# A change to a kernel

A Trainium2 kernel in Tile. Each change is traced through the code before it is run; then its result is given, and at the end why.

## The inputs

From the reference program:

~~~python
D_MODEL = 1024
BATCH = 1
SEQ = 1024
DEPTH = 1
D_CONV = D_MODEL
CONV_A_WIDTH = 3
EXPAND = 2
D_INNER = EXPAND * D_MODEL
HEAD_DIM = 64
N_HEADS = D_INNER // HEAD_DIM
N_GROUPS = 4
D_STATE = 128
SSD_CONV_WIDTH = 4
CHUNK = 128
D_XBC = D_INNER + 2 * N_GROUPS * D_STATE
D_FF = 2816
FFN_CONV_WIDTH = 3
N_IN = 2 * D_MODEL + 3 * D_CONV + D_INNER + D_XBC + N_HEADS
EPS = 1e-5
DT_MIN = 1e-3
DT_MAX = 1e-1
kernel_name = "hybrid_shortconv_ssd_gated_merge_convffn"
_drawn_inputs = setup_inputs
def setup_inputs(seed: int = 0) -> dict:
    key = jax.random.key(seed)
    ks = jax.random.split(key, 24)
    f32 = jnp.float32
    def nrm(k, shape, scale):
        return jax.random.normal(k, shape, f32) * scale
    dt0 = jnp.exp(jax.random.uniform(ks[9], (DEPTH, N_HEADS), f32)
                  * (np.log(DT_MAX) - np.log(DT_MIN)) + np.log(DT_MIN))
    dt_bias = dt0 + jnp.log(-jnp.expm1(-dt0))
    return {
        "x": nrm(ks[0], (BATCH, SEQ, D_MODEL), 1.0),
        "norm_mix_w": 1.0 + nrm(ks[1], (DEPTH, D_MODEL), 0.02),
        "w_in": nrm(ks[2], (DEPTH, D_MODEL, N_IN), D_MODEL ** -0.5),
        "conv_a_w": nrm(ks[3], (DEPTH, CONV_A_WIDTH, D_CONV), CONV_A_WIDTH ** -0.5),
        "w_a_out": nrm(ks[4], (DEPTH, D_CONV, D_MODEL), D_CONV ** -0.5),
        "ssd_conv_w": nrm(ks[5], (DEPTH, SSD_CONV_WIDTH, D_XBC), SSD_CONV_WIDTH ** -0.5),
        "ssd_conv_b": nrm(ks[6], (DEPTH, D_XBC), 0.02),
        "dt_bias": dt_bias,
        "a_log": jnp.log(jax.random.uniform(ks[7], (DEPTH, N_HEADS), f32, 1.0, 16.0)),
        "d_skip": 1.0 + nrm(ks[8], (DEPTH, N_HEADS), 0.02),
        "ssd_norm_w": 1.0 + nrm(ks[10], (DEPTH, D_INNER), 0.02),
        "w_s_out": nrm(ks[11], (DEPTH, D_INNER, D_MODEL), D_INNER ** -0.5),
        "w_o": nrm(ks[12], (DEPTH, D_MODEL, D_MODEL), D_MODEL ** -0.5),
        "norm_ffn_w": 1.0 + nrm(ks[13], (DEPTH, D_MODEL), 0.02),
        "w_up": nrm(ks[14], (DEPTH, D_MODEL, 2 * D_FF), D_MODEL ** -0.5),
        "ffn_conv_w": nrm(ks[15], (DEPTH, FFN_CONV_WIDTH, D_FF), FFN_CONV_WIDTH ** -0.5),
        "ffn_conv_b": nrm(ks[16], (DEPTH, D_FF), 0.02),
        "w_down": nrm(ks[17], (DEPTH, D_FF, D_MODEL), D_FF ** -0.5),
        "final_norm_w": 1.0 + nrm(ks[18], (D_MODEL,), 0.02),
    }
def setup_inputs(seed=0):
    import zlib
    import numpy as np
    out = dict(_drawn_inputs(seed))
    spreads = {}
    factors = {'ssd_conv_b': 4.161,
     'd_skip': 8.0,
     'ssd_norm_w': 5.981,
     'norm_ffn_w': 4.302,
     'ffn_conv_b': 6.617,
     'final_norm_w': 2.902}
    for name, (base, spread) in spreads.items():
        noise = np.random.default_rng([zlib.crc32(name.encode()), seed]).standard_normal(out[name].shape)
        drawn = base * np.exp(spread * noise) if base else spread * noise
        out[name] = __import__('jax').numpy.asarray(drawn.astype(out[name].dtype))
    for name, factor in factors.items():
        out[name] = (out[name] * factor).astype(out[name].dtype)
    return out
~~~

## The kernel

This version passes the check below. Parts that the changes do not touch are left out, as marked.

~~~python
from contextlib import ExitStack
import concourse.bass as bass
import concourse.tile as tile
from concourse import mybir
from concourse._compat import with_exitstack
from concourse.masks import make_identity
F32 = mybir.dt.float32
F32R = mybir.dt.float32r
AF = mybir.ActivationFunctionType
ALU = mybir.AluOpType
PSUM = bass.MemoryType.PSUM
DRAM = bass.MemoryType.DRAM
P = 128
SEQ = 1024
DM = 1024
HALF = 512
NK = DM // P
NG = 4
NH = 32
HG = NH // NG
HD = 64
DFF = 2816
NFF = DFF // P
KF = NFF // 2
NCH = SEQ // P
EPS = 1e-5
GA, GS, BA, CA, VA, ZZ, XB, BB, CB = 0, 8, 16, 24, 32, 40, 56, 72, 76
NIN = 80 * P
NRAW, NW, NWX, NBIG, NB4, NC2, NT2, NROW = 3, 11, 4, 14, 3, 6, 3, 6
LO_DVE = ("t1", "b22")
NWAT = 1
BEFORE = (
    ("xb", 16), ("z", 0), ("xb", 18), ("z", 2), ("xb", 20), ("xb", 22), ("xb", 0), ("xb", 2),
)
BESIDE = (
    ("xb", 4), ("z", 4), ("xb", 6), ("z", 6), ("ca", 0), ("ca", 1), ("ba", 0),
    ("xb", 8), ("z", 8), ("xb", 10), ("z", 10), ("ca", 2), ("ca", 3), ("ba", 2),
    ("xb", 12), ("z", 12), ("xb", 14), ("z", 14), ("ca", 4), ("ca", 5), ("ba", 4),
    ("ca", 6), ("ca", 7), ("ba", 6), ("gs", 0), ("gs", 2), ("gs", 4), ("gs", 6), ("ga", 6),
)
D0, DSTEP = 11, 6
STAGES = LOAD_M, LOAD_IN, DECAY, TRANS, LOAD_Z, DIAG, SQUARES, NORM = -9, -8, -6, -4, -3, 0, 3, 6
AHEAD = 300
LATE, LATE4, FIN4 = 2, 4, 2
def f32(ap):
    return ap.bitcast(F32)
@with_exitstack
def tile_block(
    ctx: ExitStack,
    tc: tile.TileContext,
    x: bass.AP,
# ... lines 52 to 71 left out
):
    nc = tc.nc
    pe, dve, act, pool, sp = nc.tensor, nc.vector, nc.scalar, nc.gpsimd, nc.sync
    def mkpool(name, bufs, **kw):
        return ctx.enter_context(tc.tile_pool(name=name, bufs=bufs, **kw))
    cst = mkpool("cst", 1)
    wp = mkpool("wp", 1)
    big = mkpool("big", 1)
    scr = mkpool("scr", 1)
# ... lines 81 to 83 left out
    scm = mixer.enter_context(tc.tile_pool(name="scm", bufs=1))
    cur = {"b4": scm, "n": NB4}
    def big_tile(name, dt=F32, shape=(P, 4, HALF)):
        return big.tile(list(shape), dt, tag="big", name=name, bufs=NBIG)
    def s4(name):
        return scr.tile([P, SEQ + 4], F32, tag="s4", name=name, bufs=3)
    def b4(name, shape=(P, SEQ)):
        return cur["b4"].tile(list(shape), F32, tag="b4", name=name, bufs=cur["n"])
    def extra_tile(name, dt=F32, shape=(P, 4, HALF)):
        return cur["x"].tile(list(shape), dt, tag="x", name=name, bufs=4)
    def c2(name, dt=F32):
        return scr.tile([P, HALF], dt, tag="c2", name=name, bufs=NC2)
    def t2(name):
        return scr.tile([P, HALF], F32, tag="t2", name=name, bufs=NT2)
    def w2(name, tag="w", dt=F32R):
        return wp.tile([P, HALF], dt, tag=tag, name=name, bufs=NW if tag == "w" else NWX)
    def row(name, w=2 * P):
        return cur["row"].tile([P, w], F32, tag="row", name=name, bufs=NROW)
    def tiny(name, w=1):
        return scr.tile([P, w], F32, tag="tiny", name=name, bufs=12)
    def mm_tile(name):
        return psm.tile([P, HALF], F32, tag="mm", name=name)
    def sd_tile(name):
        return psm.tile([P, HALF], F32, tag="sd", name=name)
    def const(shape, name, src=None):
        t = cst.tile(shape, F32, name=name)
        if src is not None:
            sp.dma_start(t, src)
        return t
    def split(v, hi, lo, eng=None):
        act.copy(hi, v)
        (eng or pool).tensor_tensor(lo, v, f32(hi), op=ALU.subtract)
    def wsplit(v, name, eng=None, tag="w"):
        hi, lo = w2(f"h_{name}", tag), w2(f"l_{name}", tag)
        split(v, hi, lo, eng)
        return hi, lo
    def load(src, name, pool=None):
        raw = (pool or wp).tile([P, 1024], F32, tag="raw", name=f"raw_{name}", bufs=2 if pool else NRAW)
        sp.dma_start(raw, src)
        return raw
    ident = const([P, P], "ident")
    make_identity(nc, ident)
    nhalf = const([P, 1], "nhalf")
    dve.memset(nhalf, -0.5)
    epsc = const([P, 1], "epsc")
    dve.memset(epsc, EPS)
    pows = []
    def rms_rows(src, wb, name, dst, junk=None):
        ss = tiny(f"ss_{name}")
        act.activation(dst if junk is None else junk, src, AF.Square, accum_out=ss)
        rs = tiny(f"rs_{name}")
        dve.tensor_scalar(rs, ss, 1.0 / DM, EPS, op0=ALU.mult, op1=ALU.add)
        r = tiny(f"r_{name}")
        pows.append(pool.tensor_tensor(r, rs, nhalf, op=ALU.pow))
        dve.scalar_tensor_tensor(dst, src, r, wb, op0=ALU.mult, op1=ALU.mult)
    def transposed(v, name, f=sd_tile):
        pts = []
        for q in range(2):
            pt = (sd_tile, f)[q](f"pt{q}_{name}")
            for k in range(4):
                kk = 4 * q + k
                pe.transpose(pt[:, k * P : (k + 1) * P], v[:, kk * P : (kk + 1) * P], ident)
            pts.append(pt.rearrange("p (k t) -> p k t", k=4))
        return pts
    COMBOS = ("a11", "a12", "a22", "s1", "s2", "s3", "s4")
    def operand(name, first=True):
        names = COMBOS[:2] if first else COMBOS[2:]
        return {
            c: (big_tile(f"{name}{c}h", F32R), big_tile(f"{name}{c}l", F32R)) for c in names
        }
    def fill_first(A, v, t, name):
        ts = slice(t * P, (t + 1) * P)
        for pt, c in zip(transposed(v, name), ("a11", "a12")):
            split(pt, A[c][0][:, :, ts], A[c][1][:, :, ts], dve)
    def fill_second(A, vts, name):
        pts, sls, sm = [], [], []
        for v, t in vts:
            pts.append(transposed(v, f"{name}{t}", mm_tile))
            sls.append(slice(t * P, (t + 1) * P))
        def piece(nm, i, f):
            return f(f"{nm}_{name}{vts[i][1]}").rearrange("p (k t) -> p k t", k=4)
        def wx(nm):
            return w2(nm, "wx", F32)
        def put(c, i, val, eng=dve):
            split(val, A[c][0][:, :, sls[i]], A[c][1][:, :, sls[i]], eng)
        def whole(c, i, f):
            o = piece(c, i, f)
            hi, lo = (f32(t[:, :, sls[i]]) for t in A[c])
            pool.tensor_tensor(o, hi, lo, op=ALU.add)
            return o
        both = range(len(vts))
        a11 = [whole("a11", i, c2) for i in both]
        s1 = [piece("s1", i, c2) for i in both]
        for i in both:
            act.copy(s1[i], pts[i][1])
            dve.tensor_tensor(s1[i], s1[i], pts[i][0], op=ALU.add)
            put("s1", i, s1[i])
        s3 = [piece("s3", i, wx) for i in both]
        for i in both:
            dve.tensor_tensor(s1[i], s1[i], a11[i], op=ALU.subtract)
            put("s2", i, s1[i])
            dve.tensor_tensor(s3[i], a11[i], pts[i][0], op=ALU.subtract)
        a12 = [whole("a12", i, wx) for i in both]
        for i in both:
            put("s3", i, s3[i], pool)
            put("a22", i, pts[i][1])
        for i in both:
            dve.tensor_tensor(a12[i], a12[i], s1[i], op=ALU.subtract)
            put("s4", i, a12[i])
    def product(ps, c, w, start=True, stop=True):
        hi, lo = (t.rearrange("p (k c) -> p k c", k=4) for t in w)
        n = 0
        for wt, ct in ((hi, c[0]), (hi, c[1]), (lo, c[0])):
            for k in range(4):
                pe.matmul(
                    ps, wt[:, k, :], ct[:, k, :],
                    start=(start and n == 0), stop=(stop and n == 11),
                )
                n += 1
    class Pair:
        def __init__(self, A, src1, src2, name, pool=None):
            self.A, self.src2, self.name = A, src2, name
            self.r1 = load(src1, f"1{name}", pool)
        def prod(self, c, v, nm, f=mm_tile):
            name = self.name
            ps = f(f"p{nm}{name}")
            eng = dve if nm in LO_DVE else pool
            tag = "wx" if nm in ("t4", "b22") else "w"
            product(ps, self.A[c], wsplit(v, f"{nm}{name}", eng, tag))
            tick()
            return ps
        def first(self, d1, late=False):
            self.d1 = d1
            p = self.prod("a11", self.r1[:, :HALF], "b11")
            self.m1 = c2(f"m1{self.name}")
            act.copy(self.m1, p)
            p = self.prod("a12", self.r1[:, HALF:], "b21")
            dve.tensor_tensor(d1[:, :HALF], self.m1, p, op=ALU.add)
            if not late:
                self.operands()
        def operands(self):
            name, b11 = self.name, self.r1[:, :HALF]
            self.r2 = load(self.src2, f"2{name}")
            self.t1, self.t2 = t2(f"t1{name}"), t2(f"t2{name}")
            pool.tensor_tensor(self.t1, self.r2[:, :HALF], b11, op=ALU.subtract)
            pool.tensor_tensor(self.t2, self.r2[:, HALF:], self.t1, op=ALU.subtract)
        def second(self, d2):
            name, m1, d1 = self.name, self.m1, self.d1
            b21, t1, tb = self.r1[:, HALF:], self.t1, self.t2
            b12, b22 = self.r2[:, :HALF], self.r2[:, HALF:]
            p5 = self.prod("s1", t1, "t1", sd_tile)
            p = self.prod("s2", tb, "t2")
            u2 = c2(f"u2{name}")
            dve.tensor_tensor(u2, m1, p, op=ALU.add)
            t3 = t2(f"t3{name}")
            pool.tensor_tensor(t3, b22, b12, op=ALU.subtract)
            p = self.prod("s3", t3, "t3")
            u3 = c2(f"u3{name}")
            dve.tensor_tensor(u3, u2, p, op=ALU.add)
            dve.tensor_tensor(u2, u2, p5, op=ALU.add)
            dve.tensor_tensor(d2[:, HALF:], u3, p5, op=ALU.add)
            pool.tensor_tensor(tb, tb, b21, op=ALU.subtract)
            p = self.prod("a22", tb, "t4", sd_tile)
            dve.tensor_tensor(d1[:, HALF:], u3, p, op=ALU.subtract)
            p = self.prod("s4", b22, "b22", sd_tile)
            dve.tensor_tensor(d2[:, :HALF], u2, p, op=ALU.add)
    def pair(A, src1, src2, name, d1, d2):
        p = Pair(A, src1, src2, name)
        p.first(d1)
        p.second(d2)
    slots, clock = {}, [None]
    def tick():
        if clock[0] is not None:
            clock[0] += 1
            for f in slots.pop(clock[0], ()):
                f()
    xd_ = [dram.tile([P, 10, SEQ], F32, name=f"ssd_in{g}") for g in range(NG)]
    tad = dram.tile([P, NK, SEQ], F32, name="tad")
    gad = dram.tile([P, NK, SEQ], F32, name="gad")
    gsd = dram.tile([P, NK, SEQ], F32, name="gsd")
    mad = dram.tile([P, NK, SEQ], F32, name="mad")
    acd = dram.tile([2, P, P], F32, name="acd")
    yd, rd = {}, {}
    for g in range(NG):
        for hf in range(2):
            yd[g, hf] = dram.tile([P, 4, HALF], F32, name=f"yd{g}{hf}")
            rd[g, hf] = dram.tile([HALF], F32, name=f"rd{g}{hf}")
    ead = dram.tile([2, P, P], F32, name="ead")
    ced = dram.tile([P, 2], F32, name="ced")
    hd = dram.tile([NCH, P, DM], F32, name="hd")
    gd = dram.tile([NFF, P, SEQ], F32, name="gd")
    s3d = dram.tile([KF, P, HALF], F32, name="s3d")
    s21d = dram.tile([KF, P, SEQ], F32, name="s21d")
    s4d = dram.tile([KF, P, HALF], F32, name="s4d")
    td = dram.tile([KF, 4, P, HALF], F32, name="td")
    halves = [slice(0, HALF), slice(HALF, SEQ)]
    QT = 2 * P
    zeros = const([P, 4], "zeros")
    dve.memset(zeros, 0.0)
    nw = s4("nw_mix")[:, :DM]
    xs = []
    for t in range(0, NCH, 2):
        xt = big_tile(f"x{t}", shape=(P, 2, DM))
        for i in range(2):
            sp.dma_start(xt[:, i, :], x[(t + i) * P : (t + i + 1) * P, :])
            xs.append(xt[:, i, :])
            if t + i == NWAT:
                sp.dma_start(nw, norm_mix_w.unsqueeze(0).to_broadcast([P, DM]))
    U = operand("u")
    def u_norm(t):
        rms_rows(xs[t], nw, f"x{t}", xs[t], s4(f"sq{t}")[:, :DM])
    for t in range(4):
        u_norm(t)
        fill_first(U, xs[t], t, f"u{t}")
    rows_ = ExitStack()
    tk = scm.tile([P, 3, 2, 4, NH], F32, name="tk")
    cdb = scm.tile([P, 4, NH, 2], F32, name="cdb")
    tri = scm.tile([P, P], F32, name="tri")
# ... lines 302 to 304 left out
        pattern=[[1, P]], channel_multiplier=-1,
    )
    cur["row"] = rows_.enter_context(tc.tile_pool(name="rowp", bufs=1))
    dt_ps = sd_tile("ps_dt")[:, :QT]
    dt_n = 0
    def dt_weights(v, nm):
        res = []
        for k in range(0, 4, 2):
            hi, lo = (
                w2(f"wdt{nm}{k}{s}")[:, : 2 * 224].rearrange("p (k c) -> p k c", k=2)
                for s in "hl"
            )
            for t in (hi, lo):
                dve.tensor_copy(
                    t, zeros[:, :2].unsqueeze(2).to_broadcast([P, 2, 224])
                )
            split(v[:, k : k + 2, :], hi[:, :, 96:128], lo[:, :, 96:128], dve)
            res.append((hi, lo))
        return res
    def dt_add(w, c, qs):
        nonlocal dt_n
        for q in qs:
            ts = slice((q % 2) * QT, (q % 2 + 1) * QT)
            for wi, ci in ((0, 0), (0, 1), (1, 0)):
                for k in range(4):
                    pe.matmul(
                        dt_ps, w[k // 2][wi][:, k % 2, 96 - 32 * q : 224 - 32 * q],
                        U[c][ci][:, k, ts], start=(dt_n == 0), stop=(dt_n == 95),
                    )
                    dt_n += 1
    wdt = row("wdt").rearrange("p (k c) -> p k c", k=NK)
    sp.dma_start(wdt, w_dt)
    dt1 = dt_weights(wdt[:, :4, :], "1")
    dt_add(dt1, "a11", (0, 1))
    dt2 = dt_weights(wdt[:, 4:, :], "2")
    dt_add(dt2, "a12", (0, 1))
    wdf = row("wdf").rearrange("p (k c) -> p k c", k=NK)[:, :4, :]
    pool.tensor_tensor(wdf, wdt[:, 4:, :], wdt[:, :4, :], op=ALU.subtract)
    head = []
    U.update(operand("u", False))
    for j in range(0, 4, 2):
        for t in (4 + j, 5 + j):
            u_norm(t)
        fill_second(U, [(xs[t], t - 4) for t in (4 + j, 5 + j)], "u")
        p = Pair(U, w_in[GA + j], w_in[GA + j + 1], f"g{GA + j}", cur["row"])
        p.first(b4(f"gt{j}"), True)
        head.append(p)
    p = Pair(U, w_in[GA + 4], w_in[GA + 5], f"g{GA + 4}")
    p.first(s4("gt4")[:, :SEQ], True)
    head.append(p)
    head[0].operands()
    dt_add(dt1, "s1", (2, 3))
    dt3 = dt_weights(wdf, "3")
# ... lines 358 to 362 left out
    act.activation(nega, nega, AF.Exp)
    dve.tensor_scalar(nega, nega, -1.0, None, op0=ALU.mult)
    caw = const([P, NK, 3], "caw", conv_a_w)
    fcw = const([P, NFF, 3], "fcw", ffn_conv_w)
# ... lines 367 to 370 left out
    dve.memset(ones, 1.0)
    def decays(ps):
        zt = row("zt")
        dve.tensor_scalar(zt, ps, dtb, None, op0=ALU.add)
        ee = row("ee")
        act.activation(ee, zt, AF.Abs)
        act.activation(ee, ee, AF.Exp, scale=-1.0)
        s1 = row("s1")
        dve.tensor_scalar(s1, ee, 2.0, None, op0=ALU.add)
        dve.reciprocal(s1, s1)
        dve.tensor_tensor(s1, ee, s1, op=ALU.mult)
        s2 = ee
        dve.tensor_tensor(s2, s1, s1, op=ALU.mult)
        pp = row("pp")
        dve.tensor_scalar(pp, s2, 1.0 / 15, None, op0=ALU.mult)
        for k in (13, 11, 9, 7, 5, 3):
            dve.scalar_tensor_tensor(pp, pp, 1.0 / k, s2, op0=ALU.add, op1=ALU.mult)
        dve.scalar_tensor_tensor(pp, pp, 1.0, s1, op0=ALU.add, op1=ALU.mult)
        dve.tensor_scalar(zt, zt, 0.0, None, op0=ALU.max)
        dtv = s1
        dve.scalar_tensor_tensor(dtv, pp, 2.0, zt, op0=ALU.mult, op1=ALU.add)
        la = zt
        dve.tensor_scalar(la, dtv, nega, None, op0=ALU.mult)
        ac = s2
        for c in range(2):
            cs = slice(c * P, (c + 1) * P)
            dve.tensor_tensor_scan(
                ac[:, cs], ones, la[:, cs], 0.0, op0=ALU.mult, op1=ALU.add
            )
        na = pp
        dve.tensor_scalar(na, ac, -1.0, None, op0=ALU.mult)
        for c in range(2):
            sp.dma_start(acd[c], na[:, c * P : (c + 1) * P])
        ac3 = ac.rearrange("h (c l) -> h c l", c=2)
        ea = row("ea")
        act.activation(ea, ac, AF.Exp)
        for c in range(2):
            sp.dma_start(ead[c], ea[:, c * P : (c + 1) * P])
        dd = la
        dve.tensor_tensor(
            dd.rearrange("h (c l) -> h c l", c=2),
            ac3[:, :, P - 1 : P].to_broadcast([P, 2, P]), ac3, op=ALU.subtract,
        )
        act.activation(dd, dd, AF.Exp)
# ... lines 415 to 418 left out
        sp.dma_start(
            cdb.rearrange("p q h c -> p (q h c)"),
            ced.rearrange("q c -> (q c)").unsqueeze(0).to_broadcast([P, 2 * P]),
        )
        tkf = tk.rearrange("p a c q h -> p (a c q h)")
        for b, arrs in enumerate(((ac, dtv), (dd,))):
            w = len(arrs) * QT
            pt = sd_tile(f"tkp{b}")[:, :w]
            for a, arr in enumerate(arrs):
                for c in range(2):
# ... lines 429 to 431 left out
    def ssd_slot(t):
        return (t // 4, t % 4) if t < 16 else ((t - 16) % 4, 4 + (t - 16) // 4)
    def taps(cv, ci, w, b):
        n = w.shape[1]
        act.activation(
            cv, ci[:, n - 1 : n - 1 + SEQ], AF.Identity, scale=w[:, n - 1 : n], bias=b
        )
        for j in range(n - 1):
            dve.scalar_tensor_tensor(
                cv, ci[:, j : j + SEQ], w[:, j : j + 1], cv, op0=ALU.mult, op1=ALU.add
            )
    def conv4(ci, t):
        cv = b4(f"cv{t}")
        taps(cv, ci, scw[:, t, :], scb[:, t : t + 1])
        act.activation(cv, cv, AF.Silu)
        g, slot = ssd_slot(t)
        act.dma_start(xd_[g][:, slot, :], cv)
    def xbc_pair(t):
        cis = [s4(f"xbc{t + i}") for i in range(2)]
        for ci in cis:
            pool.memset(ci[:, 0:3], 0.0)
        d = [ci[:, 3 : 3 + SEQ] for ci in cis]
        pair(U, w_in[XB + t], w_in[XB + t + 1], f"xb{t}", *d)
        for i in range(2):
            conv4(cis[i], t + i)
    def z_pair(t):
        zs = [b4(f"z{t + i}") for i in range(2)]
        pair(U, w_in[ZZ + t], w_in[ZZ + t + 1], f"z{t}", *zs)
        for i, z in enumerate(zs):
            act.activation(z, z, AF.Silu)
            act.dma_start(xd_[(t + i) // 4][:, 6 + (t + i) % 4, :], z)
    taken = {}
    def ca_pair(i):
        cc = b4(f"cc{i}")
        pr = s4(f"pr{i}")
        pool.memset(pr[:, 0:2], 0.0)
        pv = pr[:, 2 : 2 + SEQ]
        pair(U, w_in[CA + i], w_in[VA + i], f"cv{i}", cc, pv)
        dve.tensor_tensor(pv, pv, cc, op=ALU.mult)
        dve.tensor_scalar(cc, pv, caw[:, i, 2:3], None, op0=ALU.mult)
        for j in range(2):
            dve.scalar_tensor_tensor(
                cc, pr[:, j : j + SEQ], caw[:, i, j : j + 1], cc, op0=ALU.mult, op1=ALU.add
            )
        taken[i] = cc
    def ba_pair(i0):
        bs = [s4(f"ba{i0 + i}")[:, :SEQ] for i in range(2)]
        pair(U, w_in[BA + i0], w_in[BA + i0 + 1], f"ba{i0}", *bs)
        for i in range(2):
            cc = taken.pop(i0 + i)
            dve.tensor_tensor(cc, cc, bs[i], op=ALU.mult)
            sp.dma_start(tad[:, i0 + i, :], cc)
    def gate_pair(b, dst, j):
        gt = [b4(f"gt{b + j + i}") for i in range(2)]
        pair(U, w_in[b + j], w_in[b + j + 1], f"g{b + j}", *gt)
        gates_done(gt, dst, j)
    def gates_done(gts, dst, j):
        for i, gt in enumerate(gts):
            act.activation(gt, gt, AF.Tanh, scale=0.5)
            act.dma_start(dst[:, j + i, :], gt)
# ... lines 492 to 495 left out
        p.second(d2)
        gates_done((p.d1, d2), gad, 2 * i)
    decays(dt_ps)
    rows_.close()
    ssp = mixer.enter_context(tc.tile_pool(name="ssp", bufs=1))
    def heads(t):
        return t.rearrange("p (h d) -> p h d", h=HG)
    def tiles(t):
        return t.rearrange("p (j l) -> p j l", j=4)
    states, stats = {}, {}
    def ssd_chunk(s):
        g, c = divmod(s, NCH)
        nm = f"{g}_{c}"
        q, cc = c // 2, c % 2
        hsl = slice(g * HG, (g + 1) * HG)
        ts = slice(c * P, (c + 1) * P)
        hts = slice((c % 4) * P, (c % 4 + 1) * P)
        hq = slice(q * NH + g * HG, q * NH + (g + 1) * HG)
        m = ssp.tile([P, HG, P], F32, tag="m", name=f"m{nm}", bufs=2)
        act.dma_start(m, acd[cc, hq].unsqueeze(0).to_broadcast([P, HG, P]))
        yield
        inp = ssp.tile([P, 6, P], F32, tag="in", name=f"in{nm}", bufs=2)
        sp.dma_start(inp, xd_[g][:, 0:6, ts])
        xt, bt, ct = inp[:, 0:4, :], inp[:, 4, :], inp[:, 5, :]
        yield
        for h in range(HG):
            a = tk[:, 0, cc, q, g * HG + h : g * HG + h + 1]
            act.activation(m[:, h, :], m[:, h, :], AF.Relu, bias=a)
        act.activation(m, m, AF.Exp, scale=-1.0)
        yield
        px = sd_tile(f"px{nm}")
        for j in range(4):
            pe.transpose(px[:, j * P : (j + 1) * P], xt[:, j, :], ident)
        pb = sd_tile(f"pb{nm}")[:, :P]
        pe.transpose(pb, bt, ident)
        pc = sd_tile(f"pc{nm}")[:, :P]
        pe.matmul(pc, bt, ct, start=True, stop=True)
        xd = c2(f"xd{nm}")
        dve.tensor_tensor(
            heads(xd), heads(px),
            tk[:, 1, cc, q, hsl].unsqueeze(2).to_broadcast([P, HG, HD]), op=ALU.mult,
        )
        xe = c2(f"xe{nm}")
        for h in range(HG):
            hc = slice(h * HD, (h + 1) * HD)
            act.activation(
                xe[:, hc], px[:, hc], AF.Copy,
                scale=tk[:, 2, cc, q, g * HG + h : g * HG + h + 1],
            )
        pool.tensor_tensor(
            xt, xt, dsk[:, 4 * g : 4 * g + 4].unsqueeze(2).to_broadcast([P, 4, P]), op=ALU.mult,
        )
        bk = ssp.tile([P, P], F32, tag="bk", name=f"bk{nm}", bufs=1)
        act.copy(bk, pb)
        cb = ssp.tile([P, P], F32, tag="cb", name=f"cb{nm}", bufs=1)
        dve.tensor_tensor(cb, pc, tri, op=ALU.mult)
        dve.tensor_tensor(m, m, cb.unsqueeze(1).to_broadcast([P, HG, P]), op=ALU.mult)
        yield
        eb = c2(f"eb{nm}")
        if c > 0:
            for i in range(2):
                act.dma_start(
                    tiles(eb)[i * HD : (i + 1) * HD],
                    ead[cc, hq.start + i : hq.stop : 2].unsqueeze(0).to_broadcast([HD, 4, P]),
                )
        zt = ssp.tile([P, 4, P], F32, tag="z", name=f"zt{nm}", bufs=1)
        act.dma_start(zt, xd_[g][:, 6:10, ts])
        yield
        st = states.get(g)
        pd = sd_tile(f"pd{nm}")
        for h in range(HG):
            i, j = h % 2, h // 2
            pe.matmul(
                pd[i * HD : (i + 1) * HD, j * P : (j + 1) * P],
                xd[:, h * HD : (h + 1) * HD], m[:, h, :], start=True, stop=True,
            )
        if st is not None:
            po = sd_tile(f"po{nm}")
            for j in range(4):
                pe.matmul(
                    po[:, j * P : (j + 1) * P], st[:, j * P : (j + 1) * P], ct,
                    start=True, stop=True,
                )
        if c < NCH - 1:
            pst = sd_tile(f"pst{nm}")
            pe.matmul(pst, bk, xe, start=True, stop=True)
        if st is not None and c < NCH - 1:
            pool.tensor_tensor(
                heads(st), heads(st),
                cdb[:, q, hsl, cc : cc + 1].to_broadcast([P, HG, HD]), op=ALU.mult,
            )
        dve.tensor_tensor(xt, xt, tiles(pd), op=ALU.add)
        if st is not None:
            dve.tensor_tensor(eb, po, eb, op=ALU.mult)
            pool.tensor_tensor(xt, xt, tiles(eb), op=ALU.add)
        if c < NCH - 1:
            if st is None:
                st = ssp.tile([P, HALF], F32, tag="st", name=f"st{g}", bufs=1)
                act.copy(st, pst)
                states[g] = st
            else:
                dve.tensor_tensor(st, st, pst, op=ALU.add)
        dve.tensor_tensor(xt, xt, zt, op=ALU.mult)
        yield
        sq = eb
        act.activation(sq, xt.rearrange("p j l -> p (j l)"), AF.Square)
        act.dma_start(yd[g, c // 4][:, :, hts], xt)
        dve.tensor_tensor(sq[:, : 2 * P], sq[:, : 2 * P], sq[:, 2 * P :], op=ALU.add)
        sums = ssp.tile([P, P], F32, tag="ss", name=f"ss{nm}", bufs=1)
        dve.tensor_tensor(sums, sq[:, :P], sq[:, P : 2 * P], op=ALU.add)
        yield
        pn = sd_tile(f"pn{nm}")[:, :1]
        pe.matmul(pn, sums, ones[:, :1], start=True, stop=True)
        rs = tiny(f"yss{nm}")
        dve.tensor_scalar(rs, pn, 1.0 / HALF, EPS, op0=ALU.mult, op1=ALU.add)
        if c % 4 == 0:
            stats[g, c // 4] = tiny(f"yr{nm}", 4)
        r = stats[g, c // 4]
        pool.tensor_tensor(r[:, c % 4 : c % 4 + 1], rs, nhalf, op=ALU.pow)
        if c % 4 == 3:
            sp.dma_start(rd[g, c // 4].rearrange("(c p) -> p c", c=4), r)
        yield
    def at(n, f):
        slots.setdefault(n, []).append(f)
    NS = NG * NCH
    for s in range(NS):
        d = D0 + DSTEP * s
        ch = ssd_chunk(s)
        for o in STAGES:
            at(d + o, lambda ch=ch: next(ch))
    def run(kind, i):
        if kind == "xb":
            xbc_pair(i)
        elif kind == "z":
            z_pair(i)
        elif kind == "ca":
            ca_pair(i)
        elif kind == "ba":
            ba_pair(i)
        else:
            gate_pair(*((GA, gad) if kind == "ga" else (GS, gsd)), i)
    for item in BEFORE:
        run(*item)
# ... lines 639 to 641 left out
    while slots:
        tick()
    clock[0] = None
    mixer.close()
    late = ExitStack()
    cur["x"] = late.enter_context(tc.tile_pool(name="scx", bufs=1))
    def sub(o, p, q, eng=dve):
        eng.tensor_tensor(o, p, q, op=ALU.subtract)
    def add(o, p, q, eng=dve):
        eng.tensor_tensor(o, p, q, op=ALU.add)
    def w_sums(k):
        r, r2 = (s4(f"wd{f}{k}")[:, :SEQ] for f in range(2))
        for f, t in enumerate((r, r2)):
            sp.dma_start(t, w_down[f * KF + k])
        b11, b12 = (r[:, h] for h in halves)
        b21, b22 = (r2[:, h] for h in halves)
        sub(b11, b12, b11)
        sub(b12, b22, b12, pool)
        sub(b22, b22, b11)
        sub(b21, b22, b21, pool)
        for i, t in enumerate((b11, b22, b12, b21)):
            sp.dma_start(td[k, i], t)
    def ta_half(hf, res):
        for q in range(2):
            new = extra_tile if hf and q else big_tile
            hi, lo = new(f"tah{hf}{q}", F32R), new(f"tal{hf}{q}", F32R)
            res.append((hi, lo))
            for k in range(0, 4, 2):
                raw = load(
                    tad[:, 4 * q + k : 4 * q + k + 2, hf * HALF : (hf + 1) * HALF],
                    f"ta{hf}{q}{k}",
                ).rearrange("p (k t) -> p k t", k=2)
                split(raw, hi[:, k : k + 2, :], lo[:, k : k + 2, :], dve)
                yield
    def y_a(hf, ta, beside):
        sl = halves[hf]
        for j in range(NK):
            raw = load(w_a_out[j], f"wa{hf}{j}")
            ps = mm_tile(f"ya{hf}{j}")
            for q in range(2):
                w = wsplit(raw[:, halves[q]], f"wa{hf}{j}{q}", pool if q else dve)
                product(ps, ta[q], w, start=q == 0, stop=q == 1)
            gh = t2(f"ga{hf}{j}")
            sp.dma_start(gh, gad[:, j, sl])
            dve.scalar_tensor_tensor(gh, gh, 1.0, ps, op0=ALU.add, op1=ALU.mult)
            sp.dma_start(mad[:, j, sl], gh)
            beside(j)
    def y_half(hf, res):
        for g in range(NG):
            rb = c2(f"rb{hf}{g}")
            sp.dma_start(
                rb,
                rd[g, hf].unsqueeze(0).to_broadcast([P, HALF]),
            )
            hi, lo = big_tile(f"yh{hf}{g}", F32R), big_tile(f"yl{hf}{g}", F32R)
            res.append((hi, lo))
            yt = (extra_tile if hf else big_tile)(f"y{hf}{g}")
            sp.dma_start(yt, yd[g, hf])
            for j in range(0, 4, 2):
                raw = yt[:, j : j + 2, :]
                for i in range(2):
# ... lines 703 to 705 left out
                    )
                split(raw, hi[:, j : j + 2, :], lo[:, j : j + 2, :], dve)
                yield
    def s_out(hf, ys, beside):
        sl = halves[hf]
        mg = []
        for q in range(2):
            new = extra_tile if hf and q else big_tile
            mg.append((new(f"mh{hf}{q}", F32R), new(f"ml{hf}{q}", F32R)))
        for j in range(NK):
            ps = mm_tile(f"so{hf}{j}")
            for kk in range(2):
                raw = load(w_s_out[kk * NK + j], f"ws{hf}{j}{kk}")
                for i in range(2):
                    g = 2 * kk + i
                    w = wsplit(raw[:, halves[i]], f"ws{hf}{j}{g}", pool if i else dve)
                    product(ps, ys[g], w, start=g == 0, stop=g == NG - 1)
            gs, ma = c2(f"gs{hf}{j}"), c2(f"ma{hf}{j}")
            sp.dma_start(gs, gsd[:, j, sl])
            sp.dma_start(ma, mad[:, j, sl])
            dve.scalar_tensor_tensor(gs, gs, 1.0, ps, op0=ALU.add, op1=ALU.mult)
            dve.tensor_tensor(gs, gs, ma, op=ALU.add)
            hi, lo = mg[j // 4]
            split(gs, hi[:, j % 4, :], lo[:, j % 4, :])
            beside(j)
        return mg
    hs = {}
    nwf = s4("nw_ffn")[:, :DM]
    sp.dma_start(nwf, norm_ffn_w.unsqueeze(0).to_broadcast([P, DM]))
    def out_proj(mg, t0, nt, parts=(0, 1)):
        for n in parts:
            ns = slice(n * HALF, (n + 1) * HALF)
            pss = [(sd_tile if n == 1 and nt == 4 else mm_tile)(f"wo{n}{t0 + t}") for t in range(nt)]
            for kp in range(4):
                raw = load(w_o[4 * n + kp], f"wo{n}{t0}{kp}")
                ws = [
                    wsplit(
                        raw[:, i * HALF : (i + 1) * HALF], f"wo{n}{t0}{kp}{i}",
                        dve if i == 1 else pool,
# ... lines 745 to 760 left out
    def load_x(hf):
        for tp in range(2):
            t0 = 4 * hf + 2 * tp
            ht = extra_tile(f"h{t0}", shape=(P, 2, DM))
            sp.dma_start(ht, x[t0 * P : (t0 + 2) * P, :].rearrange("(t p) c -> p t c", t=2))
            hs[t0], hs[t0 + 1] = ht[:, 0, :], ht[:, 1, :]
# ... lines 767 to 779 left out
    def all_sums():
        for k in range(KF):
            w_sums(k)
            yield
    def beside(*gens):
        return lambda j: [next(g, None) for g in gens]
    sums = all_sums()
    ta0, ta1, ys0, ys1 = [], [], [], []
    for _ in ta_half(0, ta0):
# ... lines 789 to 796 left out
    def fill_beside(j):
        if j % 2 == 0:
            fill_first(V, v_norm(j // 2), j // 2, f"v{j // 2}")
    V = operand("v")
# ... lines 801 to 809 left out
    def ffn_first(i, late=False):
        cis[i] = ci = s4(f"fci{i}")
        pool.memset(ci[:, 0:2], 0.0)
        ffn[i] = Pair(V, w_up[i], w_up[NFF + i], f"up{i}")
        ffn[i].first(ci[:, 2 : 2 + SEQ], late)
# ... lines 815 to 822 left out
    cur.update(b4=scf, n=NB4 + 1)
    def side(name, src):
        t = scf.tile([P, SEQ], F32, tag="side", name=name, bufs=2)
        sp.dma_start(t, src)
        return t
# ... lines 828 to 856 left out
    sp.dma_start(nwo, final_norm_w.unsqueeze(0).to_broadcast([P, DM]))
    def mms(ps, t, k, aa, bb):
        ts = slice(t * P, (t + 1) * P)
        pe.matmul(ps, aa[0][:, ts], bb[0], start=k == 0, stop=False)
        pe.matmul(ps, aa[0][:, ts], bb[1], start=False, stop=False)
        pe.matmul(ps, aa[1][:, ts], bb[0], start=False, stop=k == KF - 1)
    def operands(name, srcs):
        n = 2 * len(srcs)
        hi = big_tile(f"{name}h", F32R, (P, n, HALF))
        lo = big_tile(f"{name}l", F32R, (P, n, HALF))
        for j, pr in enumerate(srcs):
            raw = wp.tile([P, 2, HALF], F32, tag="raw", name=f"{name}r{j}", bufs=NRAW)
            for x in range(2):
                sp.dma_start(raw[:, x, :], pr[x])
            js = slice(2 * j, 2 * j + 2)
            act.copy(hi[:, js, :], raw)
            if j == 0:
                sub(lo[:, js, :], raw, f32(hi[:, js, :]))
            else:
                for x, eng in ((0, dve), (1, pool)):
                    sub(lo[:, 2 * j + x, :], raw[:, x, :], f32(hi[:, 2 * j + x, :]), eng)
        return [
            tuple((hi[:, j + x, :], lo[:, j + x, :]) for x in range(2)) for j in range(0, n, 2)
        ]
    def sweep(name, srcs, nprod, late, done, ahead, beside=None):
        banks = [
            [f(f"{name}{i}{t}") for i, f in zip(range(nprod), (mm_tile, sd_tile))]
            for t in range(4)
        ]
        held = []
# ... lines 887 to 902 left out
    def rows_pair(t0):
        rt = big_tile(f"r{t0}", shape=(P, 2, DM))
        sp.dma_start(rt, hd[t0 : t0 + 2].rearrange("t p c -> p t c"))
        return [rt[:, 0, :], rt[:, 1, :]]
    sums = {}
    def norm_part(t, n, o):
        sums[t, n] = ss = tiny(f"os{t}{n}")
        act.activation(o, rows[t][:, halves[n]], AF.Square, accum_out=ss)
    def finish(t, o):
        norm_part(t, 1, o)
        rs = tiny(f"ors{t}")
        add(rs, sums[t, 0], sums[t, 1])
        dve.tensor_scalar(rs, rs, 1.0 / DM, EPS, op0=ALU.mult, op1=ALU.add)
        r = tiny(f"or{t}")
        pool.tensor_tensor(r, rs, nhalf, op=ALU.pow)
        return r
    def wd(f, k, n):
        return w_down[f * KF + k][:, halves[n]]
    def ga(f, k, h):
        return gd[f * KF + k][:, halves[h]]
    rows = []
    def srcs1(k):
        return (ga(0, k, 0), wd(0, k, 0)), (s3d[k], td[k, 2])
    def done1(t, q1, q7):
        if t == 0:
            for t0 in range(0, NCH, 2):
                rows.extend(rows_pair(t0))
        m = c2(f"dm1{t}")
        act.copy(m, q1)
        for cs in halves:
            add(rows[t][:, cs], rows[t][:, cs], q1)
        add(m, m, q7)
        for cs in halves:
            add(rows[4 + t][:, cs], rows[4 + t][:, cs], m, pool)
    sweep("d1", srcs1, 2, LATE, done1, AHEAD)
    def srcs2(k):
        return (s21d[k][:, halves[0]], td[k, 1]), (s21d[k][:, halves[1]], td[k, 0])
    def done2(t, q6, q5):
        m, o = c2(f"dm2{t}"), rows[4 + t]
        act.copy(m, q6)
        add(o[:, :HALF], o[:, :HALF], q6)
        add(m, m, q5)
        for oo in (rows[t][:, HALF:], o[:, HALF:]):
            add(oo, oo, m, pool)
    sweep("d2", srcs2, 2, LATE, done2, AHEAD)
    def srcs3(k):
        return (ga(1, k, 1), td[k, 3]), (ga(1, k, 0), wd(1, k, 0))
    def done3(t, q4, q2):
        o, o1 = rows[4 + t], rows[t][:, :HALF]
        sub(o[:, :HALF], o[:, :HALF], q4)
        add(o1, o1, q2)
        norm_part(t, 0, q2)
        pool.tensor_tensor(o1, o1, nwo[:, :HALF], op=ALU.mult)
    sweep("d3", srcs3, 2, LATE, done3, AHEAD)
    def srcs4(k):
        return ((s4d[k], wd(1, k, 1)),)
    def finish_second(k):
        t = k - FIN4
        if 0 <= t < 4:
            norm_part(4 + t, 0, c2(f"sq0{t}"))
            r, o = finish(4 + t, c2(f"sq1{t}")), rows[4 + t]
            dve.scalar_tensor_tensor(o, o, r, nwo, op0=ALU.mult, op1=ALU.mult)
            sp.dma_start(out[(4 + t) * P : (5 + t) * P, :], o)
    def done4(t, q3):
        o1, o2 = (rows[t][:, cs] for cs in halves)
        add(o2, o2, q3)
        r = finish(t, q3)
        act.activation(o1, o1, AF.Copy, scale=r)
        dve.scalar_tensor_tensor(o2, o2, r, nwo[:, HALF:], op0=ALU.mult, op1=ALU.mult)
        for cs in halves:
            sp.dma_start(out[t * P : (t + 1) * P, cs], rows[t][:, cs])
    sweep("d4", srcs4, 1, LATE4, done4, AHEAD, beside=finish_second)
def layout(inputs):
    import numpy as np
    def cols(w, kk, n):
        k, m = w.shape
        w = w.reshape(k // (P * kk), kk, P, m // n, n)
        return np.ascontiguousarray(w.transpose(0, 3, 2, 1, 4)).reshape(-1, P, kk * n)
    a = {k: np.asarray(v) for k, v in inputs.items()}
    w_in = a["w_in"][0]
    def chan(w):
        return np.ascontiguousarray(w.reshape(w.shape[0], -1, P).transpose(2, 1, 0))
    return {
# ... lines 986 to 993 left out
        "dt_bias": np.tile(a["dt_bias"][0], 4)[:, None],
        "a_log": np.tile(a["a_log"][0], 4)[:, None],
# ... lines 996 to 1006 left out
def kernel(**inputs):
# ... lines 1008 to 1014 left out
    for name, a in layout(inputs).items():
        a = np.ascontiguousarray(a)
        arrays[f"in_{name}"] = a
        args.append(
            nc.dram_tensor(f"in_{name}", a.shape, mybir.dt.from_np(a.dtype), kind="ExternalInput").ap()
        )
    args.append(nc.dram_tensor("out_0", (SEQ, DM), F32, kind="ExternalOutput").ap())
# ... lines 1022 to 1026 left out
~~~

## The check

Each version is built for the chip and then run in the instruction-level simulator with its race detector on. The run must end, and the outputs must be finite and agree with the reference within bounds. A version can fail by a data race, a semaphore race, a deadlock, NaN or inf, wrong values, a read of memory that it has not written, or a refusal by the build. The simulator fills memory that was never written with NaN and refuses most reads of bytes that still belong to an earlier tile. Tile gives a tile its slot at its first write; tiles of one tag take their slots in the order in which the code first writes them, while other ready work may be reordered; a deadlock over slots is found when the kernel is built. The race detector takes semaphore waits and drains, with what follows from them, as order. Queue order serves between TensorE's matmuls and transposes, except in the row-tile case below; on another engine it does not order a compute instruction's write after an earlier compute instruction's read, whatever the distance. It also counts as data races, when nothing orders them, two engines on one PSUM bank and 32-partition quadrant, reads included; two matmuls from different row tiles of one tiling mode into one bank and quadrant; and two Pool instructions in which different Q7 cores both read or both write the same 16 partitions, the cores being counted from each operand's start partition. A wait on an engine's compute instruction covers its earlier compute instructions. Most reads of SBUF or PSUM bytes last written under another tensor's name are refused, padding included.

## Change 1, to the kernel above

~~~diff
--- before.py
+++ after.py
@@ -26,7 +26,7 @@
 EPS = 1e-5
 GA, GS, BA, CA, VA, ZZ, XB, BB, CB = 0, 8, 16, 24, 32, 40, 56, 72, 76
 NIN = 80 * P
-NRAW, NW, NWX, NBIG, NB4, NC2, NT2, NROW = 3, 11, 4, 14, 3, 6, 3, 6
+NRAW, NW, NBIG, NB4, NC2, NT2, NROW = 3, 13, 14, 3, 6, 3, 6
 LO_DVE = ("t1", "b22")
 NWAT = 1
 BEFORE = (
@@ -39,7 +39,7 @@
     ("ca", 6), ("ca", 7), ("ba", 6), ("gs", 0), ("gs", 2), ("gs", 4), ("gs", 6), ("ga", 6),
 )
 D0, DSTEP = 11, 6
-STAGES = LOAD_M, LOAD_IN, DECAY, TRANS, LOAD_Z, DIAG, SQUARES, NORM = -9, -8, -6, -4, -3, 0, 3, 6
+STAGES = LOAD_M, LOAD_IN, DECAY, TRANS, LOAD_Z, DIAG, SQUARES, NORM = -9, -9, -6, -4, -3, 0, 3, 6
 AHEAD = 300
 LATE, LATE4, FIN4 = 2, 4, 2
 def f32(ap):
@@ -95,8 +95,8 @@
         return scr.tile([P, HALF], dt, tag="c2", name=name, bufs=NC2)
     def t2(name):
         return scr.tile([P, HALF], F32, tag="t2", name=name, bufs=NT2)
-    def w2(name, tag="w", dt=F32R):
-        return wp.tile([P, HALF], dt, tag=tag, name=name, bufs=NW if tag == "w" else NWX)
+    def w2(name, dt=F32R):
+        return wp.tile([P, HALF], dt, tag="w", name=name, bufs=NW)
     def row(name, w=2 * P):
         return cur["row"].tile([P, w], F32, tag="row", name=name, bufs=NROW)
     def tiny(name, w=1):
@@ -113,14 +113,15 @@
     def split(v, hi, lo, eng=None):
         act.copy(hi, v)
         (eng or pool).tensor_tensor(lo, v, f32(hi), op=ALU.subtract)
-    def wsplit(v, name, eng=None, tag="w"):
-        hi, lo = w2(f"h_{name}", tag), w2(f"l_{name}", tag)
+    def wsplit(v, name, eng=None):
+        hi, lo = w2(f"h_{name}"), w2(f"l_{name}")
         split(v, hi, lo, eng)
         return hi, lo
     def load(src, name, pool=None):
         raw = (pool or wp).tile([P, 1024], F32, tag="raw", name=f"raw_{name}", bufs=2 if pool else NRAW)
         sp.dma_start(raw, src)
         return raw
+    halves = [slice(0, HALF), slice(HALF, SEQ)]
     ident = const([P, P], "ident")
     make_identity(nc, ident)
     nhalf = const([P, 1], "nhalf")
@@ -162,28 +163,27 @@
             sls.append(slice(t * P, (t + 1) * P))
         def piece(nm, i, f):
             return f(f"{nm}_{name}{vts[i][1]}").rearrange("p (k t) -> p k t", k=4)
-        def wx(nm):
-            return w2(nm, "wx", F32)
+        def spare(i, n):
+            return vts[i][0][:, halves[n]].rearrange("p (k t) -> p k t", k=4)
         def put(c, i, val, eng=dve):
             split(val, A[c][0][:, :, sls[i]], A[c][1][:, :, sls[i]], eng)
-        def whole(c, i, f):
-            o = piece(c, i, f)
+        def whole(c, i, o):
             hi, lo = (f32(t[:, :, sls[i]]) for t in A[c])
             pool.tensor_tensor(o, hi, lo, op=ALU.add)
             return o
         both = range(len(vts))
-        a11 = [whole("a11", i, c2) for i in both]
+        a11 = [whole("a11", i, piece("a11", i, c2)) for i in both]
         s1 = [piece("s1", i, c2) for i in both]
         for i in both:
             act.copy(s1[i], pts[i][1])
             dve.tensor_tensor(s1[i], s1[i], pts[i][0], op=ALU.add)
             put("s1", i, s1[i])
-        s3 = [piece("s3", i, wx) for i in both]
+        s3 = [spare(i, 0) for i in both]
         for i in both:
             dve.tensor_tensor(s1[i], s1[i], a11[i], op=ALU.subtract)
             put("s2", i, s1[i])
             dve.tensor_tensor(s3[i], a11[i], pts[i][0], op=ALU.subtract)
-        a12 = [whole("a12", i, wx) for i in both]
+        a12 = [whole("a12", i, spare(i, 1)) for i in both]
         for i in both:
             put("s3", i, s3[i], pool)
             put("a22", i, pts[i][1])
@@ -208,8 +208,7 @@
             name = self.name
             ps = f(f"p{nm}{name}")
             eng = dve if nm in LO_DVE else pool
-            tag = "wx" if nm in ("t4", "b22") else "w"
-            product(ps, self.A[c], wsplit(v, f"{nm}{name}", eng, tag))
+            product(ps, self.A[c], wsplit(v, f"{nm}{name}", eng))
             tick()
             return ps
         def first(self, d1, late=False):
@@ -276,7 +275,6 @@
     s21d = dram.tile([KF, P, SEQ], F32, name="s21d")
     s4d = dram.tile([KF, P, HALF], F32, name="s4d")
     td = dram.tile([KF, 4, P, HALF], F32, name="td")
-    halves = [slice(0, HALF), slice(HALF, SEQ)]
     QT = 2 * P
     zeros = const([P, 4], "zeros")
     dve.memset(zeros, 0.0)
@@ -311,7 +309,10 @@
         res = []
         for k in range(0, 4, 2):
             hi, lo = (
-                w2(f"wdt{nm}{k}{s}")[:, : 2 * 224].rearrange("p (k c) -> p k c", k=2)
+                (
+                    cur["row"].tile([P, HALF], F32R, tag="wdt", name=f"wdt{nm}{k}{s}", bufs=4)
+                    if nm == "1" else w2(f"wdt{nm}{k}{s}")
+                )[:, : 2 * 224].rearrange("p (k c) -> p k c", k=2)
                 for s in "hl"
             )
             for t in (hi, lo):
@@ -502,7 +503,7 @@
         return t.rearrange("p (h d) -> p h d", h=HG)
     def tiles(t):
         return t.rearrange("p (j l) -> p j l", j=4)
-    states, stats = {}, {}
+    states, decayed, stats = {}, {}, {}
     def ssd_chunk(s):
         g, c = divmod(s, NCH)
         nm = f"{g}_{c}"
@@ -515,7 +516,7 @@
         act.dma_start(m, acd[cc, hq].unsqueeze(0).to_broadcast([P, HG, P]))
         yield
         inp = ssp.tile([P, 6, P], F32, tag="in", name=f"in{nm}", bufs=2)
-        sp.dma_start(inp, xd_[g][:, 0:6, ts])
+        act.dma_start(inp, xd_[g][:, 0:6, ts])
         xt, bt, ct = inp[:, 0:4, :], inp[:, 4, :], inp[:, 5, :]
         yield
         for h in range(HG):
@@ -526,9 +527,9 @@
         px = sd_tile(f"px{nm}")
         for j in range(4):
             pe.transpose(px[:, j * P : (j + 1) * P], xt[:, j, :], ident)
-        pb = sd_tile(f"pb{nm}")[:, :P]
+        pbc = sd_tile(f"pb{nm}")
+        pb, pc = pbc[:, :P], pbc[:, P : 2 * P]
         pe.transpose(pb, bt, ident)
-        pc = sd_tile(f"pc{nm}")[:, :P]
         pe.matmul(pc, bt, ct, start=True, stop=True)
         xd = c2(f"xd{nm}")
         dve.tensor_tensor(
@@ -558,7 +559,7 @@
                     tiles(eb)[i * HD : (i + 1) * HD],
                     ead[cc, hq.start + i : hq.stop : 2].unsqueeze(0).to_broadcast([HD, 4, P]),
                 )
-        zt = ssp.tile([P, 4, P], F32, tag="z", name=f"zt{nm}", bufs=1)
+        zt = ssp.tile([P, 4, P], F32, tag="z", name=f"zt{nm}", bufs=2)
         act.dma_start(zt, xd_[g][:, 6:10, ts])
         yield
         st = states.get(g)
@@ -579,27 +580,28 @@
         if c < NCH - 1:
             pst = sd_tile(f"pst{nm}")
             pe.matmul(pst, bk, xe, start=True, stop=True)
-        if st is not None and c < NCH - 1:
-            pool.tensor_tensor(
-                heads(st), heads(st),
-                cdb[:, q, hsl, cc : cc + 1].to_broadcast([P, HG, HD]), op=ALU.mult,
-            )
         dve.tensor_tensor(xt, xt, tiles(pd), op=ALU.add)
         if st is not None:
             dve.tensor_tensor(eb, po, eb, op=ALU.mult)
             pool.tensor_tensor(xt, xt, tiles(eb), op=ALU.add)
         if c < NCH - 1:
             if st is None:
-                st = ssp.tile([P, HALF], F32, tag="st", name=f"st{g}", bufs=1)
+                st = states[g] = ssp.tile([P, HALF], F32, tag="st", name=f"st{g}", bufs=1)
                 act.copy(st, pst)
-                states[g] = st
             else:
-                dve.tensor_tensor(st, st, pst, op=ALU.add)
-        dve.tensor_tensor(xt, xt, zt, op=ALU.mult)
+                dve.tensor_tensor(st, decayed[g], pst, op=ALU.add)
+        if c < NCH - 2:
+            q1, c1 = (c + 1) // 2, (c + 1) % 2
+            decayed[g] = sn = ssp.tile([P, HALF], F32, tag="sn", name=f"sn{nm}", bufs=1)
+            pool.tensor_tensor(
+                heads(sn), heads(st),
+                cdb[:, q1, hsl, c1 : c1 + 1].to_broadcast([P, HG, HD]), op=ALU.mult,
+            )
+        dve.tensor_tensor(zt, xt, zt, op=ALU.mult)
         yield
         sq = eb
-        act.activation(sq, xt.rearrange("p j l -> p (j l)"), AF.Square)
-        act.dma_start(yd[g, c // 4][:, :, hts], xt)
+        act.activation(sq, zt.rearrange("p j l -> p (j l)"), AF.Square)
+        act.dma_start(yd[g, c // 4][:, :, hts], zt)
         dve.tensor_tensor(sq[:, : 2 * P], sq[:, : 2 * P], sq[:, 2 * P :], op=ALU.add)
         sums = ssp.tile([P, P], F32, tag="ss", name=f"ss{nm}", bufs=1)
         dve.tensor_tensor(sums, sq[:, :P], sq[:, P : 2 * P], op=ALU.add)
~~~

### Trace

1. The diff, hunk by hunk.
   - Constants: `NWX` goes and `NW` rises from 11 to 13. `NBIG` stays 14.
   - `STAGES`: `LOAD_IN` moves from -8 to -9.
   - `w2`, `wsplit`: the tag "wx" is gone, so all such tiles use tag "w" in 13 slots of 2 KiB. `halves` is defined earlier.
   - `fill_second`: `s3` and `a12` no longer take "wx" tiles. They become `spare(i, 0)` and `spare(i, 1)`, the two 512-column halves of `vts[i][0]`.
   - `prod`: the operands of t4 and b22 use tag "w".
   - `dt_weights`: for `nm == "1"` four tiles of a new tag "wdt" come from the row pool.
   - `ssd_chunk`: `inp` is loaded from the ACT queue. `pb` and `pc` share one bank. `zt` has two slots. The decayed state goes to a new tile `sn`. The gated result is written into `zt`.

2. Constants and space. Tag "w" plus "wx" was 15 tiles of 2 KiB and is now 13, which frees 4 KiB. In `ssp`, `z` gains 2 KiB and `sn` adds 2 KiB, so that phase is level. The row pool held 6 x 1 KiB + 2 x 4 KiB = 14 KiB and now holds 22 KiB. `ssp`, opened after `rows_.close()`, holds 8 + 6 + 0.5 + 0.5 + 4 + 2 + 2 + 0.5 = 23.5 KiB, so the row phase stays below the phase that already fits.

3. `STAGES`. Both first stages of a chunk land on tick d - 9. `at` appends in order, so the M load precedes the input load. For s = 0, d = 11 and the load is at tick 2; it needs x tiles 0..3 and t = 16 and 20, all in `BEFORE`. For s = 8, d = 59 and the load is at tick 50; `("xb", 4)` and `("xb", 6)` end by tick 21 of seven per pair. For s = 16 the load is at tick 98, and `("xb", 10)` ends at tick 70. For s = 24 it is at 146, and `("xb", 14)` ends at 119. Every load reads chunks already stored in program order.

4. `fill_second`, the bytes. Is `vts[i][0]` free to be overwritten? The call passes `xs[t]`, a [P, 1024] view of a tile such as `xt = big_tile(f"x{t}", shape=(P, 2, DM))`. Its values are read by `pe.transpose(... v[:, kk * P : (kk + 1) * P], ident)`. All of these are written before `dve.tensor_tensor(s3[i], a11[i], pts[i][0], op=ALU.subtract)`, so the write follows a tracked read. The arithmetic is unchanged: half 0 holds s3, half 1 holds a12, with no overlap. Values are fine here.

5. `fill_second`, the lifetime. Until when do x4 and x6 now live? Before the change their last accessors were the transposes. Now `put("s3", i, s3[i], pool)` reads half 0. Then `dve.tensor_tensor(a12[i], a12[i], s1[i], ...)` and `put("s4", i, a12[i])` access half 1. A tile is released after all its accessors, so x4 lives until the s4 put of the first call, and x6 until the s4 put of the second.

6. Slots of tag "big", counted over time. Every slot is 8 KiB wide and there are `NBIG` = 14.
   - x0, x2, x4, x6 are written by DMA: 4.
   - `U = operand("u")` covers `COMBOS[:2]`, a hi and a lo each: a11h, a11l, a12h, a12l, 4 more, 8 in all.
   - After `fill_first` for t = 0..3, x0 and x2 are dead. Live: 4 + x4 + x6 = 6, with 8 free.
   - `operand("u", False)` covers five combos, ten tiles, each taking a slot at its first write.
   - In the j = 0 call the first writes come as s1h, s1l, s2h, s2l, s3h, s3l, a22h, a22l. That is 8, so all 14 slots are taken: 4 first operands, 8 second operands, x4 and x6.
   - Next comes `put("s4", 0, a12[0])`, whose `act.copy(hi, v)` is the first write of s4h. It needs a fifteenth slot.

7. Can any slot come free before that copy? The twelve U tiles are read by later products, for example `p = self.prod("a22", tb, "t4", sd_tile)` and its siblings in `first` and `second`, across all of `BEFORE` and `BESIDE`, so none is released. x4 is released only after its accessors, and the blocked `act.copy` is one: its source `a12[0]` is `xs[4][:, 512:1024]`, inside x4. The copy waits for x4, and x4 waits for the copy.

8. Could x6 give the slot instead, through reordering? `u_norm(6)` and the transposes of xs[6] may run ahead. But x6 now also holds `s3` and `a12` of the second call, and its last accessor is `put("s4", ...)` of that call, which writes s4h and s4l. Those are the same two tiles (keys of one dictionary `A`), with no slot yet. x6 therefore waits for s4h and s4l as well. The persistent operands alone need all 14 slots (4 + 10), so both x tiles must be dead before s4h and s4l both exist, and each is now an input to their filling.

9. Does this count contradict the passing code? There x4 dies after its transposes, so s4h takes its slot. s4l then waits for x6, whose transposes need only PSUM banks that are freed once s3 and a22 of the first call are put. So 14 sufficed exactly, because `a12` sat in a "wx" tile. The contradiction is absent.

10. Tag "w". `dt1` leaves it for four "wdt" slots, with four tiles written once (k = 0 and 2, hi and lo) and read up to `dt_add(dt1, "s1", (2, 3))` before `rows_.close()`. `dt2` takes four of 13. `prod` uses two each. Nothing here holds more than 13. Lines 358 to 362 are left out, and no claim rests on them.

11. `pbc`. The fp32 transpose fills columns 0..127; the matmul with `start=True` fills 128..255. Per the Trainium skill's PSUM page `first_mm` clears bits over the bank and leaves data, so `pb` survives. ACT reads `pb` and DVE reads `pc` in one bank; both belong to one tile, and Tile orders same-bank accesses of two engines within a tensor.

12. The state. At c = 0, `st` is a copy of `pst` and `sn` = st x cdb for chunk 1. At c = 3, st = `decayed[g]` (made at c = 2 with q1 = 1, c1 = 1) + `pst`. At c = 6 it uses the `sn` of c = 5; c = 7 makes no update. The recurrence matches the old one. `sn` has one slot, and the old one is read by DVE before the new first write. Pool touches only SBUF here.

13. `zt`. The product goes to `zt`, is read at SQUARES (d + 3) by ACT and by the store, and two slots carry the next load. `xt` has its last read at d + 0, before the load for s + 2 at d + 3.

14. Weighing. Everything in the SSD part and the weight slots closes. The lifetime extension of x4 and x6 against 14 "big" slots is certain on every schedule, comes early in program order, and would be met while the kernel is built, before any value exists. The forecast is a deadlock over slots at the first write of s4h.

Verdict before the run: it deadlocks (chance of passing: 3 in 100).

### Result

The version deadlocked.

~~~text
DeadlockException: Deadlock detected!
Tile us4h_318 (needed by I-389, InstTensorCopy from kernel.py::114) is waiting for a slot of tag 'big' of pool 'big' (bufs=14); all of that tag's slots are held by ua11h_133, ua11l_134, ua12h_135, ua12l_136, ua22h_310, ua22l_311, us1h_312, us1l_313, us2h_314, us2l_315, us3h_316, us3l_317, x4_127, x6_130.
Tile xbc18_1349 (needed by I-1351, InstMemset from kernel.py::453) is waiting for a slot of tag 's4' of pool 'scr' (bufs=3); all of that tag's slots are held by gt4_550, xbc16_1043, xbc17_1044.
Tile raw_1z0_1204 (needed by I-1205, InstDMACopy from kernel.py::122) is waiting for a slot of tag 'raw' of pool 'wp' (bufs=3); all of that tag's slots are held by raw_1xb16_1047, raw_2g4_884, raw_2xb16_1086.
Tile l_b22g4_971 (needed by I-973, InstTensorTensor from kernel.py::115) is waiting for a slot of tag 'w' of pool 'wp' (bufs=13); all of that tag's slots are held by h_b22g0_756, h_b22g2_863, h_b22g4_970, h_t1g2_785, h_t1g4_892, h_t4g2_845, h_t4g4_952, l_b22g0_757, l_b22g2_864, l_t1g2_786, l_t1g4_893, l_t4g2_846, l_t4g4_953.
If the tiles on a line above must be live at the same time, raise bufs= for their tag or give some of them another tag.
  line 1024, in kernel: with tile.TileContext(nc, schedule_with_timeline_sim=True) as tc:
~~~

## Trying a fix

Steps 6 to 8 found this. The message's first line matches them: us4h_318 waits in tag 'big' (bufs=14) behind twelve U tiles, x4_127 and x6_130, and `a12` sits in x4. A repair can hold `a12` outside the x tiles; tag "w" has spare slots, while 'c2' would need seven of six.

~~~diff
--- before.py
+++ after.py
@@ -184,5 +184,5 @@
             put("s2", i, s1[i])
             dve.tensor_tensor(s3[i], a11[i], pts[i][0], op=ALU.subtract)
-        a12 = [whole("a12", i, spare(i, 1)) for i in both]
+        a12 = [whole("a12", i, piece("a12", i, lambda nm: w2(nm, F32))) for i in both]
         for i in both:
             put("s3", i, s3[i], pool)
~~~

x4 now dies at the s3 puts of the first call, which gives s4h its slot, and x6 at those of the second, which need neither s4h nor s4l, so s4l follows. Tag "w" holds the dt2 and dt3 tiles, `a12` and the product operands in thirteen slots, with no added space. The second call's s3 work must be scheduled ahead of the first s4 residual. The left-out callers for V and any fault that the deadlock hid remain the risk. Chance of passing: 80 in 100.

The patched version deadlocked.

~~~text
DeadlockException: Deadlock detected!
Tile fci3_12602 (needed by I-12603, InstMemset from kernel.py::814) is waiting for a slot of tag 's4' of pool 'scr' (bufs=3); all of that tag's slots are held by fci0_12079, fci1_12186, fci2_12449.
Tile raw_1up2_12451 (needed by I-12452, InstDMACopy from kernel.py::122) is waiting for a slot of tag 'raw' of pool 'wp' (bufs=3); all of that tag's slots are held by raw_1up1_12188, raw_2up0_12120, raw_2up1_12227.
Tile t3up0_12274 (needed by I-12275, InstTensorTensor from kernel.py::238) is waiting for a slot of tag 't2' of pool 'scr' (bufs=3); all of that tag's slots are held by t1up1_12229, t2up0_12123, t2up1_12230.
If the tiles on a line above must be live at the same time, raise bufs= for their tag or give some of them another tag.
  line 1024, in kernel: with tile.TileContext(nc, schedule_with_timeline_sim=True) as tc:
~~~

### A second try, on top of the first

The first fault is gone; it hid this one. t3up0 waits in tag 't2' (bufs=3), held by t1up1, t2up0 and t2up1. raw_1up0 is released, so `tb - b21` ran and t2up0 wants only its t4 split. Formerly that split wrote "wx"; the change put it in tag "w", where h_t4up0 comes after h_t3up0 in first-write order, and h_t3up0 reads t3up0. t1up1 and t2up1 wait for `second` of up1, whose splits are later still. The 's4' and 'raw' lines likely follow from this stall. A repair has to let four tiles live: both of up1, t2up0 and t3up0. A fourth 't2' slot paid by one of thirteen "w" slots does so at level space; computing the a22 product earlier would hold a "sd" bank longer.

~~~diff
--- before.py
+++ after.py
@@ -27,5 +27,5 @@
 GA, GS, BA, CA, VA, ZZ, XB, BB, CB = 0, 8, 16, 24, 32, 40, 56, 72, 76
 NIN = 80 * P
-NRAW, NW, NBIG, NB4, NC2, NT2, NROW = 3, 13, 14, 3, 6, 3, 6
+NRAW, NW, NBIG, NB4, NC2, NT2, NROW = 3, 12, 14, 3, 6, 4, 6
 LO_DVE = ("t1", "b22")
 NWAT = 1
~~~

t1up0 is already released, so with four slots t3up0 is written beside t1up1, t2up0 and t2up1; its split, then those of t4 and b22, follow in order and free t2up0 and raw_2up0. Later pairs need no more. Tag "w" at twelve still exceeds the dt2 and dt3 eight plus one product's two, and 2 KiB moves from `wp` to `scr` with the total unchanged. Left-out FFN lines and races never reached so far are the risk. Chance of passing: 77 in 100.

The patched version passed the check.

The runs confirm that the two patches together pass, not 12 and 4 as the smallest counts; the patched version was not run on a chip. It cures both slot cycles. "'c2' would need seven of six" is false: the last read of the first `a11` tile, in the `s3` subtraction, can come before the first write of the second `s1`, so in the second call the printed lines do not keep its two `a11` live beside two `s1`, the first call's two `a12` and `m1` of g0. `a12` leaves the x tiles, and tag "w" gives up one slot. "has to let four tiles live": splitting t4 before t3 is written would free t2up0 within three. The FFN call order rests on left-out lines and tile numbers.

## Why change 1 failed

The rule that decides the first fault, that a slot is freed only after its tile's last access, is Tile's, as the message applies it. In the original kernel `s3` and `a12` sat in "wx" tiles, so each x tile died after its transposes.

The second fault rests on the rule that tiles of one tag are first written in code order. Two tags can then close a cycle that neither count shows: a tile of tag "t2" waits for a slot, the reader that would free one writes tag "w", and its turn there comes after a split that reads the waiting tile. In the original kernel the t4 split wrote tag "wx", outside that order, so three "t2" slots were enough.

On a chip. The build stops while the instructions are being ordered, so no program exists and nothing reaches a chip.

The trace in hindsight. Steps 5 to 8 decided it, and the message lists the same fourteen holders and the same s4h copy.

Step 9, "need only PSUM banks": xs[6] must first pass `u_norm`, which takes tiles of tags "s4" and "tiny", and `p.first` takes two "mm" tiles in between. The count of 14 there stands.

Step 10, "four tiles written once": each is written twice, by the zero `tensor_copy` and then by `split` on columns 96:128. The step also counts the slots of "w" without the order of first writes. Step 14, "the weight slots closes", is therefore wrong: with t4 in tag "w", three "t2" slots deadlock in the FFN part, as the first try's run showed.

Step 3 counts ticks from a clock start in left-out lines. The patched version keeps the SSD edits of steps 3 and 11 to 13, and its pass shows that the check accepts them together.

To carry over. When scratch values are moved into a tile that used to die early, recount its tag's slots over its longer life. Then check whether a first write that waits for a slot reads, directly or through a later call, the very tile that must free it. When two tags are merged, check the order of first writes as well as the count: a split that used to be free to run may now stand behind one whose input waits for the tile that it would free.
